# A change to a kernel

A Trainium2 kernel in raw Bass. Each change is traced through the code before it is run; then its result is given, and at the end why.

## The inputs

From the reference program:

~~~python
D_MODEL = 1024
BATCH = 1
SEQ = 4096
DEPTH = 1
CHUNK = 64
PLE_DIM = 256
GLA_HEADS = 4
GLA_DK = 64
GLA_DV = 128
GLA_WIDTH = GLA_HEADS * GLA_DV
GLA_QK = GLA_HEADS * GLA_DK
GATE_RANK = 16
GATE_TAU = 16.0
CONV_WIDTH = 512
CONV_K = 3
D_MIX = GLA_WIDTH + CONV_WIDTH
SPLITS = [GLA_QK, GLA_QK, GLA_WIDTH, GLA_WIDTH, GATE_RANK,
          CONV_WIDTH, CONV_WIDTH, CONV_WIDTH, CONV_WIDTH]
D_IN = int(sum(SPLITS))
EPS = 1e-6
kernel_name = "hybrid_gla_shortconv_block"
_drawn_inputs = setup_inputs
def setup_inputs(seed: int = 0) -> dict:
    key = jax.random.key(seed)
    ks = jax.random.split(key, 16)
    f32 = jnp.float32
    x = jax.random.normal(ks[0], (BATCH, SEQ, D_MODEL), f32)
    p = jax.random.normal(ks[1], (DEPTH, BATCH, SEQ, PLE_DIM), f32)
    norm_w = 1.0 + 0.02 * jax.random.normal(ks[2], (DEPTH, D_MODEL), f32)
    w_in = jax.random.normal(ks[3], (DEPTH, D_MODEL, D_IN), f32) * D_MODEL ** -0.5
    w_alpha_up = jax.random.normal(ks[4], (DEPTH, GATE_RANK, GLA_QK), f32) * GATE_RANK ** -0.5
    b_alpha = 0.5 + 0.1 * jax.random.normal(ks[5], (DEPTH, GLA_QK), f32)
    gla_norm_w = 1.0 + 0.02 * jax.random.normal(ks[6], (DEPTH, GLA_DV), f32)
    conv_w = jax.random.normal(ks[7], (DEPTH, CONV_K, CONV_WIDTH), f32) * CONV_K ** -0.5
    conv_b = 0.02 * jax.random.normal(ks[8], (DEPTH, CONV_WIDTH), f32)
    w_out = jax.random.normal(ks[9], (DEPTH, D_MIX, D_MODEL), f32) * D_MIX ** -0.5
    w_ple = jax.random.normal(ks[10], (DEPTH, PLE_DIM, D_MODEL), f32) * PLE_DIM ** -0.5
    w_ple_gate = jax.random.normal(ks[11], (DEPTH, D_MODEL, D_MODEL), f32) * D_MODEL ** -0.5
    b_ple_gate = 0.02 * jax.random.normal(ks[12], (DEPTH, D_MODEL), f32)
    final_norm_w = 1.0 + 0.02 * jax.random.normal(ks[13], (D_MODEL,), f32)
    return {"x": x, "p": p, "norm_w": norm_w, "w_in": w_in, "w_alpha_up": w_alpha_up,
            "b_alpha": b_alpha, "gla_norm_w": gla_norm_w, "conv_w": conv_w, "conv_b": conv_b,
            "w_out": w_out, "w_ple": w_ple, "w_ple_gate": w_ple_gate, "b_ple_gate": b_ple_gate,
            "final_norm_w": final_norm_w}
def setup_inputs(seed=0):
    import zlib
    import numpy as np
    out = dict(_drawn_inputs(seed))
    spreads = {}
    factors = {'norm_w': 2.899,
     'b_alpha': 3.218,
     'gla_norm_w': 178.832,
     'conv_b': 67.267,
     'b_ple_gate': 200.0,
     'final_norm_w': 20.592,
     'w_ple_gate': 30.256,
     'p': 7.363,
     'w_ple': 7.373}
    for name, (base, spread) in spreads.items():
        noise = np.random.default_rng([zlib.crc32(name.encode()), seed]).standard_normal(out[name].shape)
        drawn = base * np.exp(spread * noise) if base else spread * noise
        out[name] = __import__('jax').numpy.asarray(drawn.astype(out[name].dtype))
    for name, factor in factors.items():
        out[name] = (out[name] * factor).astype(out[name].dtype)
    return out
~~~

## The kernel

This version passes the check below. Parts that the changes do not touch are left out, as marked.

~~~python
from contextlib import ExitStack
import concourse.bass as bass
from concourse import mybir
P = 128
D_MODEL, SEQ = 1024, 4096
TB = 512
NB = SEQ // TB
KT = D_MODEL // P
HEADS, DK, DV = 4, 64, 128
QK, RANK, CHUNK = HEADS * DK, 16, 64
KA = QK + RANK
TT = TB // P
NCH = TB // CHUNK
# ... lines 14 to 23 stand in the diff
F32R = mybir.dt.float32r
ACT = mybir.ActivationFunctionType
ALU = mybir.AluOpType
GLA = 0
SUM_ROWS = P // TT
LOG_EXP = "natural_log_exp_and_others"
V_NORM, V_GLA, V_CW, V_CB, V_BG, V_FIN = 0, 8, 9, 21, 25, 33
N_VEC = 41
W_KA, W_V, W_Q, W_G, N_W = 0, 4, 8, 10, 14
# ... lines 33 to 35 left out
NP = NB // 2
# ... lines 37 to 40 left out
A_BANK = (2, 0, 1, 5)
C_BANK = (6, 3, 4, 7)
# ... lines 43 to 46 left out
RESULT = ((0, 0), (1, 1), (1, 0), (0, 1))
# ... lines 48 to 52 left out
C_RING = (6, 3)
PLE_RING = (4, 7)
# ... lines 55 to 61 stand in the diff
PREP_STORES = (1, 1, 2, 2, 1, 7)
PLAIN = ((P1, 0, 0), (P2, 0, 1), (P4, 1, 1))
# ... lines 64 to 69 left out
def build(nc, xb, pb, w_ka, w_in, w_out, w_gate, w_ple, w_up, b_alpha, vectors, masks,
          out, y_scratch, h_scratch, n_scratch, w_scratch, g_scratch):
    with ExitStack() as ctx:
        def sb(name, shape, dt=F32):
            return ctx.enter_context(nc.sbuf_tensor(name, shape, dt))
        def sem(name):
            return ctx.enter_context(nc.semaphore(name))
        def over(name, shape, at, dt=F32):
            return nc.alloc_sbuf_tensor_at(name, shape, dt, offset=at)
        ps = [ctx.enter_context(nc.psum_tensor(f"bank{i}", [P, 512], F32)) for i in range(8)]
# ... lines 80 to 82 left out
        XH = sb("XH", [P, KT, TB], F32R)
        xl_at = (nc.sbuf_base + 31) // 32 * 32
        XL = sb("XL", [P, KT, TB], F32R)
        at = (nc.sbuf_base + 31) // 32 * 32
        sb("region", [P, 78080 // 4])
        vec = sb("vec", [P, N_VEC])
        eps = sb("eps", [P, 1])
        mask_at = (nc.sbuf_base + 31) // 32 * 32
        mask = sb("mask", [P, P + 2])
        ones = sb("ones", [P, P], F32R)
        gamma = sb("gamma", [P, 2, NCH])
# ... lines 94 to 99 stand in the diff
        KAH = over("KAH", [P, KT, KA], w_at + 8 * BIG, F32R)
        KAL = over("KAL", [P, KT, KA], w_at + 8 * BIG + KT * KA * 4, F32R)
        qg_at = w_at + 8 * BIG + 2 * KT * KA * 4
        QG = over("QG", [P, 6, 2, KT, P], qg_at, F32R)
        L = over("L", [P, TT, QK], qg_at + 12 * BIG)
        v_sb = over("v_sb", [P, TT, HEADS * DV], qg_at + 13 * BIG)
        bias = over("bias", [P, QK], qg_at + 15 * BIG)
        wup = over("wup", [UP, QK], qg_at + 15 * BIG + QK * 4, F32R)
        ident = over("ident", [P, P], qg_at + 15 * BIG + 2 * QK * 4)
        RQ = over("RQ", [P, 4, 4, TB], at)
        raw = over("raw", [P, KT, TB], at)
        prep_at = at + 8 * ROW
        stage = over("stage", [P, 2, D_MODEL], prep_at)
# ... lines 113 to 121 left out
        ka_sb = over("ka_sb", [P, TT, KA], ka_at)
        sq_at = ka_at + TT * KA * 4
        sq = over("sq", [P, 2, TB], sq_at)
        L_hi = over("L_hi", [P, 2, 2 * QK], sq_at, F32R)
        r_at = sq_at + 2 * ROW
        R = over("R", [P, TB], r_at)
# ... lines 128 to 131 left out
        q_diag = [q_diag0, over("q_diag1", [P, NCH, 2, CHUNK], qd_at + 6 * ROW)]
        sg_at = qd_at + 8 * ROW
        sg = over("sg", [P, HEADS, TB], sg_at)
# ... lines 135 to 137 left out
        rt = over("rt", [P, TB], sg_at + 5 * ROW)
# ... lines 139 to 142 left out
        EA = over("EA", [P, 4, TB], at + 16 * ROW)
# ... lines 144 to 154 left out
        PL = over("PL", [P, 2, PLE_K, TB], w_at + 40 * ROW, F32R)
        PH = over("PH", [P, 2, PLE_K, TB], w_at + 44 * ROW, F32R)
        WPH = over("WPH", [P, PLE_K, KT, P], w_at + 48 * ROW, F32R)
# ... lines 158 to 165 left out
        first_squares = over("first_squares", [P, KT, TB], qg_at)
        early_ka = [L[:].rearrange("p t c -> p (t c)"), tmp[:].rearrange("p i c -> p (i c)")]
        early_v3 = over("early_v3", [P, 3, D_MODEL], sg_at)
        early_v = [early_v3[:, 0], early_v3[:, 1], early_v3[:, 2], y_sb[:].rearrange("p i c -> p (i c)")]
        consts_loaded = sem("consts_loaded")
# ... lines 171 to 177 stand in the diff
        v_lo = sem("v_lo")
# ... lines 179 to 187 stand in the diff
        x_free = sem("x_free")
        tile_done = [sem("tile_done_gla")]
        x_sq = sem("x_sq")
# ... lines 191 to 193 left out
        x_mean = sem("x_mean")
        x_root = sem("x_root")
        x_rstd = sem("x_rstd")
        n_stored = sem("n_stored")
        evacuated = sem("evacuated")
# ... lines 199 to 268 left out
        def wait_tile(eng, phase, b, i):
            if i == TILES[phase] - 1:
                eng.wait_ge(x_free, 8 * (8 * phase + b + 1))
            else:
                eng.wait_ge(tile_done[phase], (TILES[phase] - 1) * b + i + 1)
        def ka_place(b, t):
            return t if is_first(b) else t + 1
        def v_place(b, t):
            return 4 + t if is_first(b) or t > 0 else 0
# ... lines 278 to 292 left out
        def is_first(b):
            return isinstance(b, int) and b == 0
# ... lines 295 to 355 left out
                    eng.wait_ge(prep_stored[i], 16 * 4 * (3 * PREP_STORES[i] + LATE_STORES[i]))
# ... lines 357 to 364 stand in the diff
                sp.dma_start(n_scratch[b], raw[:]).then_inc(n_stored, 16)
            def store_heads(b):
                for h in range(HEADS):
                    sp.wait_ge(head_step, 2 * (4 * b + h) + H_DONE)
                    tokens = slice(h % 2 * TB // 2, (h % 2 + 1) * TB // 2)
                    sp.dma_start(y_scratch[b, :, h // 2 * 2:h // 2 * 2 + 2, tokens],
                                 y_sb[:, h % 2].rearrange("p (h t) -> p h t", h=2)).then_inc(y_stored[h % 2], 16)
# ... lines 372 to 379 stand in the diff
                    store_n(b + 1)
# ... lines 381 to 383 left out
            def first_weights():
                wait_prepared(sp, 1)
                wait_tile(sp, GLA, NB - 1, 7)
# ... lines 387 to 509 left out
            def gate(p):
# ... lines 511 to 531 left out
                stream_weights(p, 7 + P1)
# ... lines 533 to 558 stand in the diff
            store_heads(NB - 1)
# ... lines 560 to 577 left out
        def _(pool):
            pool.memset(ones[:].bitcast(F32), 1.0).then_inc(memsets, 1)
            pool.memset(eps[:], EPS).then_inc(memsets, 1)
            pool.memset(hist[:, NCH - 1], 0.0).then_inc(memsets, 1)
            for pair in range(2):
# ... lines 583 to 603 stand in the diff
                if n == W_V:
                    pool.wait_ge(ka_lo, 2)
# ... lines 606 to 618 stand in the diff
            def combine(n, ph, made, to, a, b, op):
# ... lines 620 to 622 left out
            def split(n, ph, q, made, i, j, hi_before):
                buf, hi = buffers_of(ph)
# ... lines 625 to 850 left out
        def _(pe):
            def big_tile(phase, b, i, acc_ap, products, after=None, waits=None):
                step = 8 * phase + b
                last = i == TILES[phase] - 1
                for k in range(KT):
# ... lines 856 to 860 left out
                    mm = nc.tensor.matmul(acc_ap, hl[0], hl[1], start=False, stop=(k == KT - 1))
                    if last:
                        mm.then_inc(x_free, 1)
                    elif k == KT - 1:
                        mm.then_inc(tile_done[phase], 1)
                    if after is not None:
                        after(k)
# ... lines 868 to 878 stand in the diff
                    nc.tensor.matmul(ka_bank, XH[:, k, tok], KAH[:, k], start=(k == 0), stop=False)
                    nc.tensor.matmul(ka_bank, XH[:, k, tok], KAL[:, k], start=False, stop=False)
# ... lines 881 to 887 stand in the diff
                mm.then_inc(tile_done[GLA], 1)
            def halfway(small):
                return lambda k: small() if k == 3 else None
# ... lines 891 to 895 left out
            def mean_of_split(bank, hi, lo):
                nc.tensor.matmul(ps[bank][:], ones[:], hi, start=True, stop=False)
                return nc.tensor.matmul(ps[bank][:], ones[:], lo, start=False, stop=True)
# ... lines 899 to 919 stand in the diff
                return ps[MAIN[i % 3]]
            def ka_tile(b, t, after=None):
                tok = slice(t * P, t * P + P)
# ... lines 923 to 967 stand in the diff
                big_tile(GLA, b, v_place(b, t), bank,
                         lambda k: ((XH[:, k, tok], VH[:, :, k]), (XH[:, k, tok], VL[:, :, k]),
                                    (XL[:, k, tok], VH[:, :, k])), after)
            def gla_tile(b, i, n, after=None, waits=None):
                weights(b, n)
                big_tile(GLA, b, i, main_bank(b, i)[:], stationary_w(QG[:, n - W_Q]), after, waits)
            def pair_out(b, pair, c):
                half = c // (NCH // 2)
# ... lines 976 to 987 left out
            def head_stat(b, h):
# ... lines 989 to 997 left out
                mean_of_split(SMALL, sum_hi[:], hsq_lo[:]).then_inc(head_mean, 1)
# ... lines 999 to 1005 stand in the diff
                    mm = nc.tensor.transpose(ps[SMALL][0:UP, t * P:t * P + P], a_rep[:, t], ident[:])
                mm.then_inc(aT_done, 1)
            def logits(b, i):
                for t in range(2 * i, 2 * i + 2):
                    mm = nc.tensor.matmul(ps[SMALL][:, (t % 2) * QK:(t % 2) * QK + QK],
                                          aT[:, t * P:t * P + P], wup[:], start=True, stop=True)
                mm.then_inc(z_done, 1)
# ... lines 1013 to 1048 left out
            def gla(b):
                tail = not is_first(b)
                def second_logits():
                    pe.wait_ge(z_ready, 2 * b + 1)
                    logits(b, 1)
# ... lines 1054 to 1065 left out
                if tail:
# ... lines 1067 to 1078 left out
                    logits(b, 0)
                    v_tile(b, 2, halfway(second_logits))
# ... lines 1081 to 1097 stand in the diff
                if is_last(b):
                    free_small()
                else:
                    pe.wait_ge(x_root, b + 2)
# ... lines 1102 to 1286 left out
            def turn_over(count):
                bank = ps[DS_BANK[0]][:].rearrange("p (i c) -> p i c", i=TT)
# ... lines 1289 to 1299 stand in the diff
                step(g)
# ... lines 1301 to 1303 left out
        def _(act):
            def split_hi(step, src):
                for k in range(KT):
                    act.wait_ge(n_ready, 8 * step + k + 1)
# ... lines 1308 to 1310 left out
            def x_squares(s, ks):
                for k in ks:
                    if k % 2 == 0:
                        act.wait_ge(raw_loaded[k // 2], 16 * (s + 1))
                    act.wait_ge(x_sum, 7 * (s - 1) + (max(1, k - 2) if k >= 2 else 0))
                    if k == 0 and not (isinstance(s, int) and s < 2):
                        act.wait_ge(cum_done, 2 * (s - 1))
                    nc.scalar.activation(sq[:, k % 2], raw[:, k], ACT.Square).then_inc(x_sq, 1)
            def x_sum_out(s):
                act.wait_ge(x_sum, 7 * s)
                nc.scalar.activation(sum_hi[:], R[:], ACT.Copy).then_inc(x_sum_hi, 1)
            def x_rms(s):
                act.wait_ge(x_mean, s + 1)
                nc.scalar.activation(R[:], ps[SMALL][:], ACT.Ln, bias=eps[:], scale=1.0 / D_MODEL).then_inc(
# ... lines 1325 to 1342 stand in the diff
            def ka_out(b, t):
                if not is_first(b):
# ... lines 1345 to 1359 stand in the diff
                wait_tile(act, GLA, b, 8 + t)
                for odd in range(2):
                    rows = slice(DK * odd, DK * odd + DK)
                    mm = nc.scalar.activation(
                        q_diag[t][rows, :, odd], ps[MAIN[(8 + t) % 3]][rows, :].rearrange("p (c t) -> p c t", c=NCH),
                        ACT.Copy, scale=DK ** -0.5)
                mm.then_inc(evacuated, 1)
# ... lines 1367 to 1373 stand in the diff
                    act.wait_ge(head_mean, 4 * b + h)
                nc.scalar.activation(hsq[:], ps[O_BANK[h % 2]][:], ACT.Square)
                nc.scalar.activation(sum_hi[:], ps[O_BANK[h % 2]][:], ACT.Square).then_inc(head_sq, 1)
            def head_rms(b, h):
# ... lines 1378 to 1383 stand in the diff
                nc.scalar.activation(rt[:], rt[:], ACT.Exp, scale=-0.5).then_inc(head_rstd, 1)
            def a_out(b):
# ... lines 1386 to 1388 left out
                nc.scalar.activation(aT[:], ps[SMALL][0:UP, :], ACT.Copy).then_inc(aT_hi, 1)
# ... lines 1390 to 1407 left out
            def gla(b):
                tail = not is_first(b)
                nxt = not is_last(b)
                if tail:
# ... lines 1412 to 1429 left out
                    if nxt:
                        x_squares(b + 1, (6, 7))
# ... lines 1432 to 1444 stand in the diff
                if tail:
                    head_rms(b - 1, 3)
# ... lines 1447 to 1457 stand in the diff
                g_out(b, 0)
# ... lines 1459 to 1607 left out
            def gate(p):
# ... lines 1609 to 1670 left out
                nc.scalar.preload_act_table_set(LOG_EXP)
# ... lines 1672 to 1710 stand in the diff
            act.wait_ge(up_loaded, 48)
            nc.scalar.activation(wup[:], wup_raw[:], ACT.Copy).then_inc(up_hi, 1)
# ... lines 1713 to 1718 left out
        def _(dve):
# ... lines 1720 to 1798 left out
            def state(b, ch):
                dve.wait_ge(ds_done, NCH * b + GROUP * (ch // GROUP + 1))
                if ch == 0:
                    dve.wait_ge(gamma_ready, 2 * b + 2)
                    if not is_first(b):
                        dve.wait_ge(o_done, HEADS * b)
                if not (is_first(b) and ch == 0):
                    dve.wait_ge(s_updated, 2 * (NCH * b + ch))
                for f in range(2):
                    nc.vector.scalar_tensor_tensor(out=hist[:, ch, f], in0=hist[:, (ch - 1) % NCH, f],
# ... lines 1809 to 1814 stand in the diff
                if tail:
# ... lines 1816 to 1838 left out
                split_decay(b, 0)
# ... lines 1840 to 1849 stand in the diff
                if nxt:
# ... lines 1851 to 1862 stand in the diff
                if s == 7 * ALL_STEPS:
                    return
                for h in range(2):
                    dve.wait_ge(sx_hi, 2 * s + h + 1)
                    k = slice(slot(s) + 2 * h, slot(s) + 2 * h + 2)
                    nc.vector.tensor_tensor(XL[:, k], RQ[:, OPERAND[s % 7], 2 * h:2 * h + 2], XH[:, k].bitcast(F32),
                                            ALU.subtract).then_inc(sx_lo, 1)
# ... lines 1870 to 2081 left out
            def gate(p):
# ... lines 2083 to 2130 left out
                gate_mix(p, 14)
                final_norm(p, 1, (2,))
# ... lines 2133 to 2176 stand in the diff
            over_blocks(dve, gla, apart=2)
            block_lo(0)
# ... lines 2179 to 2206 left out
    masks = np.concatenate([(same & (r[:, None] > r[None, :])) / tau,
                            ((r[:, None] // CHUNK) == np.arange(2)[None, :]) / tau, np.eye(P)],
                           axis=1).astype(np.float32)
# ... lines 2210 to 2216 left out
        "w_in": tiles(np.concatenate([v, q, g, conv], axis=1)), "w_out": tiles(np.asarray(w_out)[0]),
# ... lines 2218 to 2226 left out
    args.append(nc.dram_tensor("n_scratch", (NB, P, KT, TB), F32).ap())
# ... lines 2228 to 2233 left out
~~~

## The check

Each version is built for the chip and then run in the instruction-level simulator with its race detector on. The run must end, and the outputs must be finite and agree with the reference within bounds. A version can fail by a data race, a semaphore race, a deadlock, NaN or inf, wrong values, a read of memory that it has not written, or a refusal by the build. The simulator fills memory that was never written with NaN and refuses most reads of bytes that still belong to an earlier tile. The race detector takes semaphore waits and drains, with what follows from them, as order. Queue order serves between TensorE's matmuls and transposes, except in the row-tile case below; on another engine it does not order a compute instruction's write after an earlier compute instruction's read, whatever the distance. It also counts as data races, when nothing orders them, two engines on one PSUM bank and 32-partition quadrant, reads included; two matmuls from different row tiles of one tiling mode into one bank and quadrant; and two Pool instructions in which different Q7 cores both read or both write the same 16 partitions, the cores being counted from each operand's start partition. A wait on an engine's compute instruction covers its earlier compute instructions. Most reads of SBUF or PSUM bytes last written under another tensor's name are refused, padding included.

## Change 1, to the kernel above

~~~diff
--- before.py
+++ after.py
@@ -14,10 +14,8 @@
 PLE_K = 2
 UP = 96
 EPS = 1e-6
-FIRST_AHEAD = 2
-AHEAD_OF_MEAN, AHEAD_OF_KEYS = 10, 8
+AHEAD_OF_KEYS = 10
 V_BY_DVE = 4
-HALF_A, HALF_B = slice(0, TB // 2), slice(TB // 2, TB)
 BIG = D_MODEL * 4
 ROW = TB * 4
 F32 = mybir.dt.float32
@@ -55,7 +53,8 @@
 MAIN = (0, 1, 2)
 O_BANK = (3, 4)
 DS_BANK = (5, 6)
-FIRST_ROOT = (3, 4)
+FIRST_KEYS = (6, 3, 5, 0)
+V_BY_ACT = 2
 SMALL = 7
 H_SCALED, H_DONE = 1, 2
 TILES = {GLA: 14}
@@ -94,6 +93,7 @@
         suffix = over("suffix", [P, P], mask_at, F32R)
         member = mask[:, P:P + 2]
         member_of = sb("member_of", [P, SUM_ROWS])
+        tok_rstd = sb("tok_rstd", [P, TT])
         WC = over("WC", [P, 7, 4, 2, 4, P], w_at, F32R)
         VH = over("VH", [P, 4, KT, P], w_at, F32R)
         VL = over("VL", [P, 4, KT, P], w_at + 4 * BIG, F32R)
@@ -171,7 +171,8 @@
         vec_loaded = sem("vec_loaded")
         memsets = sem("memsets")
         stage_loaded = [sem(f"stage_loaded{i}") for i in range(2)]
-        early_loaded = [sem(f"early_loaded{i}") for i in range(6)]
+        early_loaded = [sem(f"early_loaded{i}") for i in range(4)]
+        key_loaded = [sem(f"key_loaded{i}") for i in range(4)]
         w_hi = sem("w_hi")
         ka_hi = sem("ka_hi")
         v_hi = sem("v_hi")
@@ -179,9 +180,9 @@
         w_ready = sem("w_ready")
         ka_lo = sem("ka_lo")
         raw_loaded = [sem(f"raw_loaded{i}") for i in range(4)]
-        first_loaded = [sem(f"first_loaded{i}") for i in range(4)]
-        first_sq, first_mean, first_root = (sem(f"first_{i}") for i in ("sq", "mean", "root"))
-        first_rstd, first_n, first_hi, first_lo = (sem(f"first_{i}") for i in ("rstd", "n", "hi", "lo"))
+        first_row, ident_loaded, first_half_stored = (sem(i) for i in ("first_row", "ident_loaded", "first_half_stored"))
+        first_sum, first_scaled = (sem(f"first_{i}") for i in ("sum", "scaled"))
+        tok_done, tok_ready, v_hi_late = (sem(i) for i in ("tok_done", "tok_ready", "v_hi_late"))
         n_ready = sem("n_ready")
         x_hi = sem("x_hi")
         x_lo = sem("x_lo")
@@ -357,8 +358,8 @@
         block = ctx.enter_context(nc.Block())
         @block.sync
         def _(sp):
-            def load_raw(dst, src, step):
-                for c in range(4):
+            def load_raw(dst, src, pairs):
+                for c in pairs:
                     sp.dma_start(dst[:, 2 * c:2 * c + 2], src[:, 2 * c:2 * c + 2]).then_inc(raw_loaded[c], 16)
             def store_n(b):
                 sp.wait_ge(n_ready, 8 * (b + 1))
@@ -372,8 +373,14 @@
             def gla(b):
                 if not is_last(b):
                     sp.wait_ge(x_lo, 8 * (b + 1))
-                    sp.wait_ge(n_stored, 16 * (b + 1))
-                    load_raw(raw, xb[b + 1], b + 1)
+                    if is_first(b):
+                        sp.wait_ge(first_half_stored, 16)
+                        load_raw(raw, xb[1], range(2))
+                        sp.wait_ge(n_stored, 16)
+                        load_raw(raw, xb[1], range(2, 4))
+                    else:
+                        sp.wait_ge(n_stored, 16 * (b + 1))
+                        load_raw(raw, xb[b + 1], range(4))
                 if not is_first(b):
                     store_heads(b - 1)
                 if not is_last(b):
@@ -533,26 +540,22 @@
                 load_p(p + 1, 1)
                 stream_weights(p, 7 + P6)
                 stream_weights(p, 7 + P7)
-            for c in range(4):
-                sp.dma_start(raw[:, 2 * c:2 * c + 2, HALF_A], xb[0, :, 2 * c:2 * c + 2, HALF_A]).then_inc(
-                    first_loaded[c], 16)
+            sp.dma_start(raw[:, 0], xb[0, :, 0]).then_inc(first_row, 16)
             sp.dma_start(vec[:], vectors).then_inc(vec_loaded, 16)
-            for i in range(2):
-                sp.dma_start(early_ka[i][:, 0:2 * KA], w_ka[:, 4 + 2 * i:6 + 2 * i].rearrange("p k c -> p (k c)")).then_inc(
-                    early_loaded[i], 16)
-            for c in range(4):
-                sp.dma_start(raw[:, 2 * c:2 * c + 2, HALF_B], xb[0, :, 2 * c:2 * c + 2, HALF_B]).then_inc(
-                    raw_loaded[c], 16)
+            sp.dma_start(raw[:, 1], xb[0, :, 1]).then_inc(raw_loaded[0], 16)
+            load_raw(raw, xb[0], range(1, 4))
+            sp.dma_start(ident[:], masks[:, P + 2:]).then_inc(ident_loaded, 16)
+            for i in range(4):
+                sp.dma_start(early_v[i], w_in[i]).then_inc(early_loaded[i], 16)
             sp.dma_start(mask[:], masks[:, 0:P + 2]).then_inc(consts_loaded, 16)
-            sp.dma_start(ident[:], masks[:, P + 2:]).then_inc(consts_loaded, 16)
             sp.dma_start(bias[:], b_alpha).then_inc(consts_loaded, 16)
             sp.wait_ge(memsets, 6)
             for i in range(3):
                 sp.dma_start(wup_raw[32 * i:32 * i + RANK], w_up).then_inc(up_loaded, 16)
-            for i in range(4):
-                sp.dma_start(early_v[i], w_in[i]).then_inc(early_loaded[2 + i], 16)
-            sp.wait_ge(first_n, 8)
-            store_n(0)
+            sp.wait_ge(n_ready, 4)
+            sp.dma_start(n_scratch[0, :, 0:4], raw[:, 0:4]).then_inc(first_half_stored, 16)
+            sp.wait_ge(n_ready, 8)
+            sp.dma_start(n_scratch[0, :, 4:8], raw[:, 4:8]).then_inc(n_stored, 16)
             for b in range(NB):
                 gla(b)
             first_weights()
@@ -583,21 +586,31 @@
                 pool.memset(q_diag[pair][:], 0.0).then_inc(memsets, 1)
             pool.memset(wup_raw[:], 0.0).then_inc(memsets, 1)
             pool.memset(member_of[:], 0.0).then_inc(memsets, 1)
-            def source(n):
-                if n < W_V:
-                    return w_ka[:, 2 * n:2 * n + 2].rearrange("p k c -> p (k c)")
-                return w_in[n - W_V]
             def load(n):
                 if n >= W_Q + 2:
                     pool.wait_ge(w_ready, splits(n - 2))
-                src = source(n)
-                pool.dma_start(stage[:, n % 2, 0:src.shape[1]], src).then_inc(stage_loaded[n % 2], 16)
-            load(0)
-            load(1)
-            for n in range(2):
-                pool.wait_ge(stage_loaded[n], 16)
-                pool.tensor_scalar(KAH[:, 2 * n:2 * n + 2], stage[:, n, 0:2 * KA].rearrange("p (k c) -> p k c", k=2),
-                                   1.0, 0.0, ALU.mult, ALU.add).then_inc(w_hi, 1)
+                pool.dma_start(stage[:, n % 2], w_in[n - W_V]).then_inc(stage_loaded[n % 2], 16)
+            def key_hi(n):
+                pool.wait_ge(key_loaded[n], 16)
+                src = stage[:, n, 0:2 * KA] if n < 2 else early_ka[n - 2][:, 0:2 * KA]
+                pool.tensor_scalar(KAH[:, 2 * n:2 * n + 2], src.rearrange("p (k c) -> p k c", k=2),
+                                   1.0, 0.0, ALU.mult, ALU.add).then_inc(ka_hi, 1)
+            def pair_of_squares(n):
+                pool.wait_ge(x_sq, 2 * n + 2)
+                pool.tensor_tensor(first_squares[:, 2 * n], first_squares[:, 2 * n], first_squares[:, 2 * n + 1],
+                                   ALU.add).then_inc(first_sum, 1)
+            key_hi(0)
+            key_hi(1)
+            pair_of_squares(0)
+            key_hi(2)
+            pair_of_squares(1)
+            key_hi(3)
+            pair_of_squares(2)
+            pair_of_squares(3)
+            for i in range(V_BY_ACT, 4):
+                pool.wait_ge(early_loaded[i], 16)
+                pool.tensor_scalar(VH[:, i], early_v[i].rearrange("p (k c) -> p k c", k=KT),
+                                   1.0, 0.0, ALU.mult, ALU.add).then_inc(v_hi_late, 1)
             for n in range(W_V, N_W):
                 if W_Q < n < N_W - 1:
                     load(n + 1)
@@ -606,13 +619,14 @@
                     load(W_Q)
                     load(W_Q + 1)
                     pool.wait_ge(v_lo, V_BY_DVE)
+                    pool.wait_ge(x_mean, 1)
                 if W_Q - V_BY_DVE <= n < W_Q:
                     continue
-                pool.wait_ge(stage_loaded[n % 2], 16 * (n // 2 - 2))
+                pool.wait_ge(stage_loaded[n % 2], 16 * (n // 2 - 3))
                 hi, lo = QG[:, n - W_Q, 0], QG[:, n - W_Q, 1]
                 src = stage[:, n % 2].rearrange("p (k c) -> p k c", k=KT)
                 pool.tensor_scalar(hi, src, 1.0, 0.0, ALU.mult, ALU.add).then_inc(w_hi, 1)
-                pool.wait_ge(w_hi, n - W_Q + 3)
+                pool.wait_ge(w_hi, n - W_Q + 1)
                 pool.tensor_tensor(lo, src, hi.bitcast(F32), ALU.subtract).then_inc(w_ready, 1)
             def buffers_of(ph):
                 return (PB, prep_hi) if ph < 3 else (PB_late, hi_late)
@@ -868,11 +882,11 @@
             def first_tiles(b, after, between):
                 tok = slice(0, P)
                 step = 8 * GLA + b
-                v_bank = main_bank(b, 0)[:, :].rearrange("p (s c) -> p s c", s=4)
+                first_bank = main_bank(b, 0)[:, :].rearrange("p (s c) -> p s c", s=4)
                 for k in range(KT):
                     pe.wait_ge(x_hi, 8 * step + k + 1)
-                    nc.tensor.matmul(v_bank, XH[:, k, tok], VH[:, :, k], start=(k == 0), stop=False)
-                    nc.tensor.matmul(v_bank, XH[:, k, tok], VL[:, :, k], start=False, stop=False)
+                    nc.tensor.matmul(first_bank, XH[:, k, tok], VH[:, :, k], start=(k == 0), stop=False)
+                    nc.tensor.matmul(first_bank, XH[:, k, tok], VL[:, :, k], start=False, stop=False)
                     after(k)
                 ka_bank = main_bank(b, 1)[:, 0:KA]
                 for k in range(KT):
@@ -881,7 +895,7 @@
                 between()
                 for k in range(KT):
                     pe.wait_ge(x_lo, 8 * step + k + 1)
-                    mm = nc.tensor.matmul(v_bank, XL[:, k, tok], VH[:, :, k], start=False, stop=(k == KT - 1))
+                    mm = nc.tensor.matmul(first_bank, XL[:, k, tok], VH[:, :, k], start=False, stop=(k == KT - 1))
                 mm.then_inc(tile_done[GLA], 1)
                 for k in range(KT):
                     mm = nc.tensor.matmul(ka_bank, XL[:, k, tok], KAH[:, k], start=False, stop=(k == KT - 1))
@@ -899,21 +913,21 @@
             def x_stats(s):
                 pe.wait_ge(x_split, s)
                 mean_of_split(SMALL, sum_hi[:], R_lo[:]).then_inc(x_mean, 1)
-            def add_first_square(half, k, squared):
-                pe.wait_ge(squared, k + 1)
-                return nc.tensor.matmul(ps[SMALL][:, half], ones[:].bitcast(F32), first_squares[:, k, half],
-                                        start=(k == 0), stop=(k == KT - 1), skip_group_check=True)
-            def add_second_squares(k):
-                if k > 3:
-                    return
-                if k == 0:
-                    pe.wait_ge(first_root, 1)
-                add_first_square(HALF_B, 2 * k, x_sq)
-                mm = add_first_square(HALF_B, 2 * k + 1, x_sq)
-                if k == 3:
-                    mm.then_inc(x_mean, 1)
+            def first_stats():
+                for n in range(KT // 2):
+                    pe.wait_ge(first_sum, n + 1)
+                    mm = nc.tensor.matmul(ps[SMALL][:], ones[:].bitcast(F32), first_squares[:, 2 * n],
+                                          start=(n == 0), stop=(n == KT // 2 - 1))
+                mm.then_inc(x_mean, 1)
+            def token_logs():
+                pe.wait_ge(ident_loaded, 16)
+                pe.wait_ge(x_root, 1)
+                for t in range(TT):
+                    mm = nc.tensor.matmul(ps[SMALL][:, 2 * t:2 * t + 2], R[:, t * P:t * P + P], ident[:, 0:2],
+                                          start=True, stop=True)
+                mm.then_inc(tok_done, 1)
             def main_bank(b, i):
-                if i >= 3:
+                if i >= 6 or i >= 3 and not is_first(b):
                     pe.wait_ge(evacuated, 14 * b + i - 2)
                 elif not is_first(b):
                     pe.wait_ge(evacuated, 14 * b - (1, 0, 2)[i] if i != 2 else 14 * b - 2)
@@ -923,45 +937,36 @@
                 big_tile(GLA, b, ka_place(b, t), main_bank(b, ka_place(b, t))[:, 0:KA],
                          lambda k: ((XH[:, k, tok], KAH[:, k]), (XH[:, k, tok], KAL[:, k]),
                                     (XL[:, k, tok], KAH[:, k])), after)
-            def key_pair(half, after):
-                b = 0
-                tiles = range(2 * half, 2 * half + 2)
-                banks = [main_bank(b, ka_place(b, t))[:, 0:KA] for t in tiles]
-                tokens = [slice(t * P, t * P + P) for t in tiles]
+            def first_keys():
+                tokens = [slice(t * P, t * P + P) for t in range(TT)]
+                banks = [ps[i][:, 0:KA] for i in FIRST_KEYS]
                 for k in range(KT):
-                    if half == 0:
-                        if k % 2 == 0:
-                            pe.wait_ge(ka_lo, k // 2 + 1)
-                        pe.wait_ge(first_hi, k + 1)
-                    else:
-                        pe.wait_ge(x_hi, k + 1)
+                    if k % 2 == 0:
+                        pe.wait_ge(ka_lo, k // 2 + 1)
+                    pe.wait_ge(x_hi, k + 1)
                     for acc_ap, tok in zip(banks, tokens):
                         nc.tensor.matmul(acc_ap, XH[:, k, tok], KAH[:, k], start=(k == 0), stop=False)
                         nc.tensor.matmul(acc_ap, XH[:, k, tok], KAL[:, k], start=False, stop=False)
-                    if half == 0:
-                        pe.wait_ge(first_lo, k + 1)
-                    else:
-                        pe.wait_ge(x_lo, k + 1)
+                    pe.wait_ge(x_lo, k + 1)
                     for acc_ap, tok in zip(banks, tokens):
                         mm = nc.tensor.matmul(acc_ap, XL[:, k, tok], KAH[:, k], start=False, stop=(k == KT - 1))
                         if k == KT - 1:
                             mm.then_inc(tile_done[GLA], 1)
-                    after(k)
             def first_v_tile(b, after):
                 tok = slice(0, P)
-                bank = main_bank(b, v_place(b, 0))[:, :].rearrange("p (s c) -> p s c", s=4)
-                pe.wait_ge(v_hi, 4)
+                bank = ps[MAIN[v_place(b, 0) % 3]][:, :].rearrange("p (s c) -> p s c", s=4)
+                pe.wait_ge(v_hi, V_BY_ACT)
+                pe.wait_ge(v_hi_late, 4 - V_BY_ACT)
                 for k in range(KT):
                     nc.tensor.matmul(bank, XH[:, k, tok], VH[:, :, k], start=(k == 0), stop=False)
                     nc.tensor.matmul(bank, XL[:, k, tok], VH[:, :, k], start=False, stop=False)
-                after()
+                    after(k)
                 pe.wait_ge(v_lo, V_BY_DVE)
                 for k in range(KT):
                     mm = nc.tensor.matmul(bank, XH[:, k, tok], VL[:, :, k], start=False, stop=(k == KT - 1))
                 mm.then_inc(tile_done[GLA], 1)
             def v_tile(b, t, after=None):
                 if is_first(b):
-                    pe.wait_ge(ka_lo, W_V)
                     pe.wait_ge(v_lo, V_BY_DVE)
                 tok = slice(t * P, t * P + P)
                 bank = main_bank(b, v_place(b, t))[:, :].rearrange("p (s c) -> p s c", s=4)
@@ -999,7 +1004,7 @@
             def turn_a(b):
                 pe.wait_ge(evacuated, 14 * b + ka_place(b, 3) + 1)
                 if is_first(b):
-                    pe.wait_ge(x_root, 1)
+                    pe.wait_ge(tok_ready, 1)
                 else:
                     pe.wait_ge(head_root, 4 * (b - 1) + 2)
                 for t in range(TT):
@@ -1081,17 +1086,16 @@
                     v_tile(b, 3, lambda k: head_stat(b - 1, 2) if k == 2 else None)
                     head_stat(b - 1, 3)
                 else:
-                    key_pair(0, add_second_squares)
-                    key_pair(1, lambda k: None)
-                    pe.wait_ge(consts_loaded, 48)
+                    first_keys()
+                    first_stats()
+                    first_v_tile(b, lambda k: token_logs() if k == 5 else None)
+                    v_tile(b, 1, halfway(lambda: turn_a(b)))
+                    pe.wait_ge(consts_loaded, 32)
                     pe.wait_ge(suffix_ready, 2)
-                    first_v_tile(b, lambda: turn_a(b))
                     pe.wait_ge(up_ready, 1)
                     pe.wait_ge(aT_ready, b + 1)
                     logits(b, 0)
-                    v_tile(b, 1)
-                    second_logits()
-                    v_tile(b, 2)
+                    v_tile(b, 2, halfway(second_logits))
                     v_tile(b, 3)
                 gla_tile(b, 8, W_Q)
                 gla_tile(b, 9, W_Q + 1, halfway(next_stats))
@@ -1289,11 +1293,6 @@
                 for _ in range(count):
                     nc.tensor.matmul(bank, ones[:], ones[:].unsqueeze(1).broadcast_to([P, TT, P]), start=True, stop=True)
             pe.wait_ge(memsets, 1)
-            turn_over(AHEAD_OF_MEAN)
-            pe.wait_ge(memsets, 5)
-            for k in range(KT):
-                mm = add_first_square(HALF_A, k, first_sq)
-            mm.then_inc(first_mean, 1)
             turn_over(AHEAD_OF_KEYS)
             over_blocks(pe, gla, apart=2)
             for g in range(STEPS):
@@ -1325,18 +1324,21 @@
                     x_root, 1)
                 act.wait_ge(x_root, s + 1)
                 nc.scalar.activation(R[:], R[:], ACT.Exp, scale=-0.5).then_inc(x_rstd, 1)
-            def first_square(half, loaded, ks, done):
-                for k in ks:
-                    if k % 2 == 0:
-                        act.wait_ge(loaded[k // 2], 16)
-                    nc.scalar.activation(first_squares[:, k, half], raw[:, k, half], ACT.Square).then_inc(done, 1)
-            def first_rms(half, mean, root, rstd):
-                act.wait_ge(mean, 1)
-                nc.scalar.activation(R[:, half], ps[SMALL][:, half], ACT.Ln, bias=eps[:], scale=1.0 / D_MODEL
-                                     ).then_inc(root, 1)
-                act.wait_ge(root, 1)
-                nc.scalar.activation(ps[FIRST_ROOT[half is HALF_B]][:, half], R[:, half], ACT.Exp, scale=-0.5).then_inc(
-                    rstd, 1)
+            def first_squares_of(n):
+                nc.scalar.activation(first_squares[:, 2 * n:2 * n + 2], raw[:, 2 * n:2 * n + 2], ACT.Square).then_inc(
+                    x_sq, 2)
+            def first_rms():
+                act.wait_ge(x_mean, 1)
+                nc.scalar.activation(R[:], ps[SMALL][:], ACT.Ln, bias=eps[:], scale=1.0 / D_MODEL).then_inc(x_root, 1)
+                act.wait_ge(x_root, 1)
+                act.wait_ge(tok_done, 1)
+                nc.scalar.activation(tok_rstd[:], ps[SMALL][:, 0:2 * TT].rearrange("p (t c) -> p t c", c=2)[:, :, 0],
+                                     ACT.Exp, scale=-0.5).then_inc(tok_ready, 1)
+                act.wait_ge(v_lo, 4)
+                nc.scalar.activation(rt[:], R[:], ACT.Exp, scale=-0.5).then_inc(x_rstd, 1)
+                act.wait_ge(tok_ready, 1)
+            def token_scale(b, t):
+                return tok_rstd[:, t:t + 1] if is_first(b) else 1.0
             def evacuate(b, i, dst, src, func=ACT.Copy, scale=1.0):
                 wait_tile(act, GLA, b, i)
                 nc.scalar.activation(dst, src, func, scale=scale).then_inc(evacuated, 1)
@@ -1345,15 +1347,16 @@
                     act.wait_ge(ds_done, NCH * b)
                     act.wait_ge(kdec, 2 * b)
                 wait_tile(act, GLA, b, ka_place(b, t))
-                bank = ps[MAIN[ka_place(b, t) % 3]]
-                nc.scalar.activation(ka_sb[:, t, 0:QK], bank[:, 0:QK], ACT.Copy)
+                bank = ps[FIRST_KEYS[t] if is_first(b) else MAIN[ka_place(b, t) % 3]]
+                scale = token_scale(b, t)
+                nc.scalar.activation(ka_sb[:, t, 0:QK], bank[:, 0:QK], ACT.Copy, scale=scale)
                 nc.scalar.activation(a_rep[:, t].rearrange("p (i r) -> p i r", r=RANK),
                                      bank[:, QK:KA].unsqueeze(1).broadcast_to([P, UP // RANK, RANK]),
-                                     ACT.Copy).then_inc(evacuated, 1)
+                                     ACT.Copy, scale=scale).then_inc(evacuated, 1)
             def v_out(b, t):
                 if not is_first(b):
                     act.wait_ge(ds_done, NCH * b)
-                evacuate(b, v_place(b, t), v_sb[:, t], ps[MAIN[v_place(b, t) % 3]][:])
+                evacuate(b, v_place(b, t), v_sb[:, t], ps[MAIN[v_place(b, t) % 3]][:], scale=token_scale(b, t))
             def q_out(b, t):
                 if not is_first(b):
                     act.wait_ge(o_done, HEADS * b)
@@ -1367,7 +1370,11 @@
             def g_out(b, h):
                 if not is_first(b):
                     act.wait_ge(head_step, 2 * (4 * (b - 1) + h // 2 * 2 + 1) + H_DONE)
-                evacuate(b, 10 + h, sg[:, h], ps[MAIN[(10 + h) % 3]][:], ACT.Silu)
+                if is_first(b):
+                    act.wait_ge(first_scaled, h + 1)
+                    nc.scalar.activation(sg[:, h], sg[:, h], ACT.Silu).then_inc(evacuated, 1)
+                else:
+                    evacuate(b, 10 + h, sg[:, h], ps[MAIN[(10 + h) % 3]][:], ACT.Silu)
             def head_squares(b, h):
                 act.wait_ge(o_done, 4 * b + h + 1)
                 if h > 0:
@@ -1378,6 +1385,8 @@
                 act.wait_ge(head_mean, 4 * b + h + 1)
                 if h > 0:
                     act.wait_ge(head_step, 2 * (4 * b + h - 1) + H_SCALED)
+                elif is_first(b):
+                    act.wait_ge(first_scaled, HEADS)
                 nc.scalar.activation(rt[:], ps[SMALL][:], ACT.Ln, bias=eps[:], scale=1.0 / DV).then_inc(
                     head_root, 1)
                 act.wait_ge(head_root, 4 * b + h + 1)
@@ -1432,13 +1441,10 @@
                     head_squares(b - 1, 3)
                     head_rms(b - 1, 2)
                 else:
-                    ka_out(b, 2)
-                    ka_out(b, 3)
                     a_out(b)
-                    x_squares(b + 1, range(4))
                     v_out(b, 0)
-                    x_squares(b + 1, range(4, 8))
                     v_out(b, 1)
+                    x_squares(b + 1, range(8))
                 v_out(b, 2)
                 log_sigmoid(b)
                 log_sigmoid_ln(b)
@@ -1447,11 +1453,13 @@
                 if nxt:
                     x_sum_out(b + 1)
                 v_out(b, 3)
-                q_out(b, 0)
+                if tail:
+                    q_out(b, 0)
                 if nxt:
                     x_rms(b + 1)
                 rows_out(b)
-                q_out(b, 1)
+                if tail:
+                    q_out(b, 1)
                 gamma_out(b)
                 decay_out(b, 0)
                 decay_out(b, 1)
@@ -1672,39 +1680,32 @@
                 last_square(2)
                 last_square(3)
                 out_rms(p, 0)
-            def key_hi(i):
-                act.wait_ge(early_loaded[i], 16)
-                nc.scalar.activation(KAH[:, 2 * i + 4:2 * i + 6],
-                                     early_ka[i][:, 0:2 * KA].rearrange("p (k c) -> p k c", k=2),
-                                     ACT.Copy).then_inc(ka_hi, 1)
             def value_hi(tiles):
                 for i in tiles:
-                    act.wait_ge(early_loaded[2 + i], 16)
+                    act.wait_ge(early_loaded[i], 16)
                     nc.scalar.activation(VH[:, i], early_v[i].rearrange("p (k c) -> p k c", k=KT), ACT.Copy).then_inc(
                         v_hi, 1)
+            for n in range(4):
+                dst = stage[:, n, 0:2 * KA] if n < 2 else early_ka[n - 2][:, 0:2 * KA]
+                act.dma_start(dst, w_ka[:, 2 * n:2 * n + 2].rearrange("p k c -> p (k c)")).then_inc(
+                    key_loaded[n], 16)
+            nc.scalar.preload_act_table_set(LOG_EXP)
             act.wait_ge(memsets, 5)
-            nc.scalar.preload_act_table_set(LOG_EXP)
-            first_square(HALF_A, first_loaded, range(KT), first_sq)
-            first_rms(HALF_A, first_mean, first_root, first_rstd)
+            act.wait_ge(vec_loaded, 16)
             for k in range(KT):
-                act.wait_ge(first_n, k + 1)
-                nc.scalar.activation(XH[:, k, HALF_A], raw[:, k, HALF_A], ACT.Copy).then_inc(first_hi, 1)
-                if k == 0 or k == 3:
-                    key_hi(k // 3)
-                if 0 < k < 5:
-                    first_square(HALF_B, raw_loaded, range(2 * k - 2, 2 * k), x_sq)
-                if k == 5:
-                    value_hi((0,))
-            first_rms(HALF_B, x_mean, x_root, x_rstd)
-            value_hi((1,))
-            for k in range(KT):
-                act.wait_ge(n_ready, k + 1)
-                nc.scalar.activation(XH[:, k, HALF_B], raw[:, k, HALF_B], ACT.Copy).then_inc(x_hi, 1)
-                if k < 2:
-                    ka_out(0, k)
-                elif k in (3, 5):
-                    value_hi((2 + k // 5,))
-            act.wait_ge(consts_loaded, 48)
+                if k == 0:
+                    act.wait_ge(first_row, 16)
+                elif k == 1 or k % 2 == 0:
+                    act.wait_ge(raw_loaded[k // 2], 16)
+                nc.scalar.activation(XH[:, k], raw[:, k], ACT.Copy, scale=vec[:, V_NORM + k:V_NORM + k + 1]).then_inc(
+                    x_hi, 1)
+                if k % 2 == 1:
+                    first_squares_of(k // 2)
+            value_hi(range(V_BY_ACT))
+            first_rms()
+            for t in range(TT):
+                ka_out(0, t)
+            act.wait_ge(consts_loaded, 32)
             nc.scalar.activation(suffix[:], mask[:, 0:P], ACT.Copy).then_inc(suffix_ready, 1)
             act.wait_ge(memsets, 7)
             nc.scalar.activation(member_of[:, 0:2], member, ACT.Copy).then_inc(suffix_ready, 1)
@@ -1809,6 +1810,22 @@
                                                    scalar=gamma[:, f, ch:ch + 1],
                                                    in1=ps[DS_BANK[ch % 2]][:, ds_cols(ch, f)],
                                                    op0=ALU.mult, op1=ALU.add).then_inc(s_updated, 1)
+            def scale_q(t):
+                wait_tile(dve, GLA, 0, 8 + t)
+                dve.wait_ge(evacuated, 8 + t)
+                for odd in range(2):
+                    rows = slice(DK * odd, DK * odd + DK)
+                    mm = nc.vector.scalar_tensor_tensor(
+                        out=q_diag[t][rows, :, odd],
+                        in0=ps[MAIN[(8 + t) % 3]][rows, :].rearrange("p (c t) -> p c t", c=NCH), scalar=DK ** -0.5,
+                        in1=rt[rows, :].rearrange("p (c t) -> p c t", c=NCH), op0=ALU.mult, op1=ALU.mult)
+                mm.then_inc(evacuated, 1)
+            def scale_g(h):
+                wait_tile(dve, GLA, 0, 10 + h)
+                if h == 0:
+                    dve.wait_ge(v_lo, V_BY_DVE)
+                nc.vector.tensor_tensor(sg[:, h], ps[MAIN[(10 + h) % 3]][:], rt[:], ALU.mult).then_inc(
+                    first_scaled, 1)
             def gla(b):
                 tail = not is_first(b)
                 nxt = not is_last(b)
@@ -1840,10 +1857,16 @@
                 split_decay(b, 1)
                 if tail:
                     head(b - 1, 3)
+                else:
+                    scale_q(0)
                 if nxt:
                     dve.wait_ge(x_rstd, b + 2)
                     normalise(b + 1, range(0, 4))
+                if not tail:
+                    scale_q(1)
                 decay_k(b, 0)
+                if not tail:
+                    scale_g(0)
                 if nxt:
                     normalise(b + 1, range(4, 5))
                 decay_k(b, 1)
@@ -1851,12 +1874,18 @@
                     normalise(b + 1, range(5, 6))
                 for ch in range(GROUP):
                     state(b, ch)
+                if not tail:
+                    scale_g(1)
                 if nxt:
                     normalise(b + 1, range(6, 8))
                 for ch in range(GROUP, NCH):
                     state(b, ch)
+                if not tail:
+                    scale_g(2)
                 if nxt:
                     split_lo(b + 1, raw, range(6))
+                    if not tail:
+                        scale_g(3)
                     split_squares(b, 0)
                     split_lo(b + 1, raw, range(6, 8))
             def block_lo(s):
@@ -2133,44 +2162,36 @@
                 gate_mix(p, 15)
                 final_norm(p, 0)
             def key_low(n):
-                if n < 2:
-                    dve.wait_ge(w_hi, n + 1)
-                    src = stage[:, n, 0:2 * KA]
-                else:
-                    dve.wait_ge(ka_hi, n - 1)
-                    src = early_ka[n - 2][:, 0:2 * KA]
+                dve.wait_ge(ka_hi, n + 1)
+                src = stage[:, n, 0:2 * KA] if n < 2 else early_ka[n - 2][:, 0:2 * KA]
                 k = slice(2 * n, 2 * n + 2)
                 nc.vector.tensor_tensor(KAL[:, k], src.rearrange("p (k c) -> p k c", k=2), KAH[:, k].bitcast(F32),
                                         ALU.subtract).then_inc(ka_lo, 1)
-            def first_normalise(half, k, done):
-                nc.vector.scalar_tensor_tensor(out=raw[:, k, half], in0=raw[:, k, half],
-                                               scalar=vec[:, V_NORM + k:V_NORM + k + 1],
-                                               in1=ps[FIRST_ROOT[half is HALF_B]][:, half],
-                                               op0=ALU.mult, op1=ALU.mult).then_inc(done, 1)
-            def first_low(half, k, hi_done, done):
-                dve.wait_ge(hi_done, k + 1)
-                nc.vector.tensor_tensor(XL[:, k, half], raw[:, k, half], XH[:, k, half].bitcast(F32),
-                                        ALU.subtract).then_inc(done, 1)
+            def first_low(k):
+                dve.wait_ge(x_hi, k + 1)
+                nc.vector.scalar_tensor_tensor(out=XL[:, k], in0=raw[:, k], scalar=vec[:, V_NORM + k:V_NORM + k + 1],
+                                               in1=XH[:, k].bitcast(F32), op0=ALU.mult, op1=ALU.subtract).then_inc(
+                    x_lo, 1)
+            def first_normalise(k):
+                nc.vector.scalar_tensor_tensor(out=raw[:, k], in0=raw[:, k],
+                                               scalar=vec[:, V_NORM + k:V_NORM + k + 1], in1=rt[:],
+                                               op0=ALU.mult, op1=ALU.mult).then_inc(n_ready, 1)
             dve.wait_ge(memsets, 5)
             dve.wait_ge(vec_loaded, 16)
-            dve.wait_ge(first_rstd, 1)
-            for k in range(KT + FIRST_AHEAD):
-                if k < KT:
-                    first_normalise(HALF_A, k, first_n)
-                if k % 2 == 1 and k < KT:
+            for k in range(KT):
+                if k % 2 == 0:
                     key_low(k // 2)
-                if k >= FIRST_AHEAD:
-                    first_low(HALF_A, k - FIRST_AHEAD, first_hi, first_lo)
-            dve.wait_ge(x_rstd, 1)
-            for k in range(KT + FIRST_AHEAD):
-                if k < KT:
-                    first_normalise(HALF_B, k, n_ready)
-                if k >= FIRST_AHEAD:
-                    first_low(HALF_B, k - FIRST_AHEAD, x_hi, x_lo)
-            for i in range(4 - V_BY_DVE, 4):
-                dve.wait_ge(v_hi, i + 1)
+                first_low(k)
+            for i in range(4):
+                if i < V_BY_ACT:
+                    dve.wait_ge(v_hi, i + 1)
+                else:
+                    dve.wait_ge(v_hi_late, i - V_BY_ACT + 1)
                 nc.vector.tensor_tensor(VL[:, i], early_v[i].rearrange("p (k c) -> p k c", k=KT),
                                         VH[:, i].bitcast(F32), ALU.subtract).then_inc(v_lo, 1)
+            dve.wait_ge(x_rstd, 1)
+            for k in range(KT):
+                first_normalise(k)
             dve.wait_ge(up_hi, 1)
             rows = slice(64, 64 + RANK)
             nc.vector.tensor_tensor(wup[rows], wup_raw[rows], wup[rows].bitcast(F32), ALU.subtract).then_inc(up_ready, 1)
~~~

### Trace

1. Hunks in order.
   - Constants: FIRST_KEYS = (6, 3, 5, 0), V_BY_ACT = 2.
   - New SBUF tensor `tok_rstd` [P, 4].
   - New semaphores `key_loaded`, `first_row`, `ident_loaded`, `first_half_stored`, `first_sum`, `first_scaled`, `tok_done`, `tok_ready`, `v_hi_late`.
   - SP: block 0 is loaded by rows, stored in halves, and reloaded in halves.
   - Pool: rounds the keys and V tiles 2 and 3, and sums pairs of squares.
   - PE: four key tiles together, `first_stats`, `token_logs`, new bank waits.
   - ACT: XH = raw·norm_w with no rstd; rstd enters at evacuation.
   - DVE: `first_low`, a later `first_normalise`, `scale_q`, `scale_g`.

2. Space. `tok_rstd` adds 16 bytes. XH and XL take 32768, region 78080. From `w_at` to the end of `ident` is 8·4096 + 17408 + 15·4096 + 1024 + 1024 + 512 = 114176. vec, eps, mask, ones, gamma and member_of add about 1392. With `tok_rstd` this is 226432 of 229376 bytes before padding. The reservation of the `w_at` area is left out, so the total cannot be closed; the growth is one small row.

3. Loads of block 0. Row 0 increments `first_row`, row 1 `raw_loaded[0]`, and pairs 1 to 3 their own semaphores. ACT waits `first_row` at k=0, `raw_loaded[0]` at k=1, `raw_loaded[1]` at k=2; k=3 rides on the same DMA. Each `raw_loaded` ends at 16, so `16 * (s + 1)` = 32 for s=1 still fits. `vec_loaded` is waited on by ACT and DVE before the scale is read. A [P,1] scale is an operand the Trainium skill's ScalarE page gives to ACTIVATE.

4. Squares. `first_squares_of(n)` adds 2 to `x_sq`, and Pool waits 2n+2: 2, 4, 6, 8. The total stays 8, as s=1 needs. Is an increment of 2 legal? The Trainium skill's overview lists compute increments as 1; nothing printed shows the builder refusing 2. This remains a risk, not a finding. Pool adds rows 2n and 2n+1 from partition 0, both operands in SBUF. PE waits `first_sum` n+1 and sums four rows into bank 7, start at n=0 and stop at n=3.

5. Does QG overwrite `first_squares` early? They share `qg_at`. Pool reaches its first QG write only after `pool.wait_ge(x_mean, 1)`, which follows all four matmuls and, through `first_sum`, Pool's own reads. Closed.

6. Keys. ACT DMAs fill stage[:, 0], stage[:, 1] and the two `early_ka` buffers. Pool waits `key_loaded[n]`, writes KAH, increments `ka_hi`; DVE waits n+1. Pool reloads stage for n=8 after `ka_lo` reaches 2, so both readers are done. Counts: `16 * (n // 2 - 3)` gives 16, 16, 32, 32, 48, 48 for n = 8..13. `w_hi` is now only QG's: n=8 waits 1. All match.

7. Banks. `turn_over` writes bank 5 on PE before the key group there, which queue order covers. Keys use 6, 3, 5, 0. V tile 0 (i=4) is bank 1 and i=5 is bank 2, both first uses. i=6 uses bank 0 and waits evacuated 4, so key tile 3 is out. i=7 waits 5 for bank 1, i=8 waits 6 for bank 2, i=9 waits 7, i=10 waits 8, i=11 waits 9, i=12 waits 10, i=13 waits 11. Each value names the previous user. Banks 3, 5 and 6 are rewritten only after `turn_a`, which waits evacuated 4.

8. Bank 7. Stats go to Ln, which increments `x_root`. `token_logs` waits `x_root` and writes columns 0:8; `tok_rstd` is read after `tok_done`; `turn_a` waits `tok_ready`. out[token, j] = R[j, token], since ident picks partition j, and R is equal on all partitions. The four start=True matmuls clear bits, but each is a complete group, so data stays (the Trainium skill's PSUM page: bits are cleared, not data). `ident_loaded` covers ident.

9. Startup cycle? ACT waits `tok_done` after Ln. PE reaches `token_logs` needing `v_hi` 2 (issued by ACT before `first_rms`), `v_hi_late` 2 (Pool, after `x_sq` 8 and loads) and `x_root`. ACT then waits `v_lo` 4, which DVE supplies without `x_rstd`. No loop.

10. rt. At sg_at + 5·ROW it lies in the second half of early_v3[2]. ACT writes it after `v_lo` 4, which follows Pool's and DVE's reads. Its first overwrite in `head_rms(0, 0)` waits `first_scaled` 4. sg covers early_v 0 and 1; `scale_g(0)` waits `v_lo` 4. Other overlays of rt are left out.

11. raw. `first_normalise` writes raw on DVE after `first_low` read it there, and queue order does not serve. The path is `first_low`, later `v_lo`, ACT's wait, `x_rstd`, DVE's wait. ACT's XH and square reads precede `x_rstd` on ACT and are covered. Stores wait `n_ready` 4 and 8; reloads wait `first_half_stored` and `n_stored`. R is next written by DVE after `x_rstd`, which follows PE's read through `tok_done`.

12. `evacuated` now has two producers. ACT gives 1 to 8. `scale_q(0)` waits 8 and gives 9; `scale_q(1)` waits 9 and gives 10. ACT's `g_out` waits `first_scaled` 1, a later DVE instruction than both, and gives 11. No value has two possible makers. Block 1 waits 13, 14, 12 for banks 0, 1, 2, whose last tiles were i = 12, 13, 11. Closed.

13. Operands of `scale_q`: in0 PSUM and in1 SBUF, both on rows 0:64 or 64:128, shape [64, 8, 64]; only one PSUM tensor. Pool's zeros in q_diag precede DVE's `memsets` 5 wait. `scale_g` has the same mix, [128, 512]. Neither has two SBUF inputs.

14. Later cycle? Tile 11 needs `scale_q(0)`, which sits after `split_decay(b, 1)`. ACT issues both `decay_out` calls before `g_out(b, 0)`. Where PE's cumulative matmuls stand is decided by PE lines that are left out, although the wait on `x_root` b+2 after tile 9 suits freeing bank 7 for them. `scale_g(3)` follows `split_lo(1, raw, range(6))`, so ACT must issue its next splits before `g_out` 3; that order is left out too.

15. ACT order in block 0: `a_out`, v 0, v 1, then all x_squares. These need the reload (DVE's `n_ready`) and `x_sum` up to 6. Of `evacuated`, PE's tiles 6 and 7 need only 4 and 5. `second_logits` inside v tile 2 needs `z_ready`, which needs only the first logits as far as the print shows.

16. Values. k, a and v have tokens on partitions and take `tok_rstd`. q and g have tokens on the free axis and take rt. `n_scratch[0]` holds raw·norm_w·rt. XL is raw·norm_w minus XH. Each output gets rstd exactly once.

17. Weighing. No printed line yields a fault. The riskiest new access is the in-place write of raw by `first_normalise` after DVE's own reads; `act.wait_ge(v_lo, 4)` before `x_rstd` closes it. What remains is the unseen issue order around tiles 11 and 13, which could deadlock, and the increment of 2. The forecast is a pass.

Verdict before the run: it passes the check (chance of passing: 70 in 100).

### Result

The version passed the check. It also gave the right result on a Trainium2 chip.

## Why change 1 passed

A near version deadlocked:

~~~text
DeadlockException: Deadlock detected!
simulate(): machine quiescent with 32 timeline(s) still parked — deadlock:
  core 0 I-11628: parked on SemWait { wait: SyncWait { sync_type: semaphore, id: 138, ant_name: Some("x_sum"), wait_mode: sem_ge_imm, wait_value: Some(1), wait_reg: None }, receive_overhead_ns: 8 }
  core 0 I-14084: parked on SemWait { wait: SyncWait { sync_type: semaphore, id: 137, ant_name: Some("x_sq"), wait_mode: sem_ge_imm, wait_value: Some(10), wait_reg: None }, receive_overhead_ns: 7 }
[cut]
~~~

From that version to this one:

~~~diff
--- before.py
+++ after.py
@@ -182,5 +182,5 @@
         raw_loaded = [sem(f"raw_loaded{i}") for i in range(4)]
         first_row, ident_loaded, first_half_stored = (sem(i) for i in ("first_row", "ident_loaded", "first_half_stored"))
-        first_sq, first_sum, first_scaled = (sem(f"first_{i}") for i in ("sq", "sum", "scaled"))
+        first_sum, first_scaled = (sem(f"first_{i}") for i in ("sum", "scaled"))
         tok_done, tok_ready, v_hi_late = (sem(i) for i in ("tok_done", "tok_ready", "v_hi_late"))
         n_ready = sem("n_ready")
@@ -597,5 +597,5 @@
                                    1.0, 0.0, ALU.mult, ALU.add).then_inc(ka_hi, 1)
             def pair_of_squares(n):
-                pool.wait_ge(first_sq, n + 1)
+                pool.wait_ge(x_sq, 2 * n + 2)
                 pool.tensor_tensor(first_squares[:, 2 * n], first_squares[:, 2 * n], first_squares[:, 2 * n + 1],
                                    ALU.add).then_inc(first_sum, 1)
@@ -1327,5 +1327,5 @@
             def first_squares_of(n):
                 nc.scalar.activation(first_squares[:, 2 * n:2 * n + 2], raw[:, 2 * n:2 * n + 2], ACT.Square).then_inc(
-                    first_sq, 1)
+                    x_sq, 2)
             def first_rms():
                 act.wait_ge(x_mean, 1)
~~~

The easiest place to break was the count of `x_sq`. Block 0 no longer squares row by row: `first_squares_of(n)` runs four times, one instruction for two rows. Later steps still count eight squares per block, as the printed `x_squares` does with one increment per row. The line that keeps this right is `x_sq, 2)`: four increments of 2 leave `x_sq` at 8, and Pool's `pool.wait_ge(x_sq, 2 * n + 2)` asks for 2, 4, 6, 8.

In the near version the same activation incremented `first_sq` by 1, so `x_sq` was still 0 when block 1's squares began. Its message shows a wait for `x_sq` of 10, that is 8 + 2: the first pair of block 1. The other instruction shown, of 32 parked, waits for `x_sum` of 1, which fits `act.wait_ge(x_sum, 7 * (s - 1) + (max(1, k - 2) if k >= 2 else 0))` at s=1, k=2. So likely ACT stopped after two squares, with `x_sq` at 2, waiting for a sum whose maker waited for 10. The maker of `x_sum` is in lines left out; the message does not name the engines. The deciding rule, that a wait needs its absolute count, comes from the code and the message.

The trace in hindsight. The forecast was right. Step 4 decided it: "The total stays 8, as s=1 needs", though the line with the wait for 10 is left out, so that need was unprinted there. The run settles step 4's doubt about an increment of 2: it built and ran, on the chip too. It also settles the order around tiles 11 and 13 in step 14 and the logits in step 15, which rested on left-out lines. Step 2's total stayed open for the same reason; the build had room. Recounted: QG waits 16, 16, 32, 32, 48, 48; `evacuated` 8 from ACT, 9 and 10 from DVE, then ACT's four. One number is false: step 15 has block 1's squares wait for `x_sum` up to 6, but the printed `x_squares` asks at s=1, k=7 for max(1, 5) = 5; the conclusion there does not rest on it. Step 17 named the raw rewrite as riskiest; it closes through `v_lo`, but the count of `x_sq` was the nearer danger.

To carry over. When a prologue merges several counted instructions into one, or moves them to another semaphore, recount what the later steps' absolute waits expect that semaphore to hold after the prologue.
